# A change to a kernel

A Trainium2 kernel in raw Bass. Each change is traced through the code before it is run; then its result is given, and at the end why.

## The inputs

From the reference program:

~~~python
D_MODEL = 1024
BATCH = 1
SEQ = 256
DEPTH = 2
CTX_LEN = 256
GRID_W = 64
EPS = 1e-6
SSM_WIDTH = 512
SSM_GROUP = 16
SSM_GROUPS = SSM_WIDTH // SSM_GROUP
SSM_STATE = 64
DT_MIN = 0.001
DT_MAX = 0.1
RET_WIDTH = 512
RET_HEADS = 4
RET_HEAD_DIM = RET_WIDTH // RET_HEADS
RET_CHUNK = 128
ROPE_BASE = 10000.0
PEER_HEADS = 8
PEER_NKEYS = 128
PEER_EXPERTS = PEER_NKEYS * PEER_NKEYS
PEER_DKEY = 128
PEER_TOPK = 16
PEER_BLOCK = 128
IN_COLS = SSM_WIDTH + 4 * RET_WIDTH + 2 * D_MODEL
IN_SPLITS = (SSM_WIDTH, SSM_WIDTH + RET_WIDTH, SSM_WIDTH + 2 * RET_WIDTH,
             SSM_WIDTH + 3 * RET_WIDTH, SSM_WIDTH + 4 * RET_WIDTH,
             SSM_WIDTH + 4 * RET_WIDTH + D_MODEL)
kernel_name = "hybrid_s5_retention_peer_diffusion_trunk"
~~~

The reference program's inputs, by name, type and shape:

~~~text
x: float32 [1, 256, 1024]
c: float32 [1, 1024]
ctx: float32 [1, 256, 1024]
c_ctx: float32 [1024]
w_mod: float32 [2, 1024, 6144]
b_mod: float32 [2, 6144]
norm1_g: float32 [2, 1024]
norm2_g: float32 [2, 1024]
w_in: float32 [2, 1024, 4608]
ssm_B_re: float32 [2, 32, 64, 16]
ssm_B_im: float32 [2, 32, 64, 16]
ssm_C_re: float32 [2, 32, 16, 64]
ssm_C_im: float32 [2, 32, 16, 64]
ssm_D: float32 [2, 512]
ssm_lam_re_f: float32 [2, 32, 64]
ssm_lam_im_f: float32 [2, 32, 64]
ssm_log_dt_f: float32 [2, 32]
ssm_lam_re_b: float32 [2, 32, 64]
ssm_lam_im_b: float32 [2, 32, 64]
ssm_log_dt_b: float32 [2, 32]
w_ssm_glu: float32 [2, 512, 2048]
ret_decay_f: float32 [2, 4]
ret_decay_b: float32 [2, 4]
w_ret_up: float32 [2, 512, 1024]
w_out: float32 [2, 1024, 1024]
peer_w_q: float32 [2, 1024, 1024]
peer_sub_keys: float32 [2, 8, 2, 128, 64]
peer_u: float32 [2, 16384, 1024]
peer_v: float32 [2, 16384, 1024]
final_norm_g: float32 [1024]
~~~

## The kernel

This version passes the check below. Parts that the changes do not touch are left out, as marked.

~~~python
import math
from contextlib import ExitStack
import concourse.bass as bass
import numpy as np
from concourse import mybir
P = 128
DM = 1024
KD = DM // P
CTX, SEQ = 256, 256
TL = CTX + SEQ
DEPTH = 2
SSM = 512
NT = 16
CT = SSM // P
RH = 4
# ... lines 16 to 22 stand in the diff
MOD_UNITS = 24
FRONT_UNITS = 6
DIST_UNIT = 1
S5_ITER = 4
MERGE_UNITS, OUT_UNITS, WQ_UNITS = 8, 4, 4
# ... lines 28 to 65 left out
def front_at(l, k):
    return 3 * k if l == 0 else k
# ... lines 68 to 86 left out
    for st in STAGES:
# ... lines 88 to 90 left out
BASE = first_units()
# ... lines 92 to 114 left out
def norms_before(st):
    return [s for s in STAGES if s[0] in ("norm1", "norm2", "final")].index(st)
class Chain:
    def __init__(self, eng, sem):
        self.eng, self.sem, self.n, self.extra = eng, sem, 0, None
    def value(self):
        return self.n if self.extra is None else self.extra + self.n
    def link(self, ins):
        self.mark(ins)
        self.eng.wait_ge(self.sem, self.value())
# ... lines 125 to 132 left out
def build_program(nc, a, until=None):
    stages = STAGES if until is None else STAGES[:until]
    ctx = ExitStack()
    with ctx:
        def sb(name, shape, dt=F32, on=ctx):
            return on.enter_context(nc.sbuf_tensor(name, shape, dt))
        def sem(name):
            return ctx.enter_context(nc.semaphore(name))
        lend = ExitStack()
# ... lines 142 to 147 stand in the diff
        cst = sb("cst", [P, C_N])
# ... lines 149 to 151 left out
        modT = sb("modT", [P, DEPTH, 6, KD, 2])
        gain = sb("gain", [P, DEPTH, 2, KD, 2])
        lend = ExitStack()
# ... lines 155 to 167 stand in the diff
        uT = sb("uT", [P, CT, TL], on=lend)
        lend.close()
        uL = sb("uL", [P, CT, TL], F32R, on=mix)
        vN = sb("vN", [P, TL // P, SSM], on=mix)
# ... lines 172 to 177 stand in the diff
        gL = sb("gL", [P, RH, TL], F32R, on=lend)
        lend.close()
        sb("pj_space", [P, 24, TL], on=mix)
        qT, gT, gsT, grT = pj[:, 0:4, :], pj[:, 4:8, :], pj[:, 8:16, :], pj[:, 16:24, :]
        sub = ExitStack()
# ... lines 183 to 186 left out
        sub = ExitStack()
        sq1 = sb("sq1", [P, KD, TL], on=sub)
        sb("rows_space", [P, 3 * DM], on=sub)
        rs1 = sb("rs1", [P, TL], on=sub)
        sub.close()
        sub = ExitStack()
# ... lines 193 to 195 left out
        phase = sb("phase", [P, NG, 17], on=sub)
# ... lines 197 to 202 stand in the diff
        late = ExitStack()
        mrowL = sb("mrowL", [P, 3 * DM], on=late)
        late.close()
# ... lines 206 to 211 stand in the diff
        sub.close()
        sub = ExitStack()
# ... lines 214 to 220 left out
        sub = ExitStack()
        mL = sb("mL", [P, KD, TL], F32R, on=sub)
        sub.close()
        sub = ExitStack()
# ... lines 225 to 247 left out
        over = ExitStack()
        spill = sb("spill", [P, 2, NK - NEAR, 8], on=over)
        over.close()
        over = ExitStack()
# ... lines 252 to 258 left out
        last_ = ExitStack()
# ... lines 260 to 265 stand in the diff
        rs2 = sb("rs2", [P, 256], on=over)
# ... lines 267 to 270 left out
        sc = sb("sc", [P, 2, NH * 2, NK], on=over)
        sc2 = sb("sc2", [P, 4, NK], on=over)
        cand = sb("cand", [P, 2, CANDS], on=over)
        cand2 = sb("cand2", [P, 2, CANDS], on=over)
        top = sb("top", [P, 2, NH * 2, TOPK], on=over)
# ... lines 276 to 279 left out
        place = sb("place", [P, 2 * NH * TOPK], on=over)
        placei = sb("placei", [P, 2, 2 * NH * TOPK], U32, on=over)
# ... lines 282 to 289 left out
        over = ExitStack()
# ... lines 291 to 293 left out
        over = ExitStack()
# ... lines 295 to 297 left out
        ps = ctx.enter_context(nc.psum_tensor("ps", [P, 8, 512], F32))
# ... lines 299 to 308 left out
        cond_zero, cond_ready, mod_row, mod_col, mod_done = sem("cond_zero"), sem("cond_ready"), sem("mod_row"), sem("mod_col"), sem("mod_done")
# ... lines 310 to 315 left out
        u2_ps, u2_copied, s_ps, s_taken, hx_ready = (
            sem("u2_ps"), sem("u2_copied"), sem("s_ps"), sem("s_taken"), sem("hx_ready"))
        yn_ps, yn_ready, yt_ps = sem("yn_ps"), sem("yn_ready"), sem("yt_ps")
        sq_ready, mean_ready, std_ready, h_ready = sem("sq_ready"), sem("mean_ready"), sem("std_ready"), sem("h_ready")
        h_scaled = sem("h_scaled")
        proj_out = sem("proj_out")
# ... lines 322 to 337 left out
        a_ready, act_ready, w_ready, y_ready, y_col = (
# ... lines 339 to 344 stand in the diff
        rows_ps = sem("rows_ps")
# ... lines 346 to 351 stand in the diff
            return s5p[:, k, :] if k < 6 else s5w[:, k - 6, :]
        def bc_part(u, n, w=1):
            return ring[:, u % RING, n * P:(n + w) * P]
        def arrived(eng, u, i=None, per=0):
            n = 16 * (u // RING + 1)
            eng.wait_ge(unit_in[u % RING], n if i is None else i * (16 * per // RING) + n)
        def unit_used(eng, u, i=None, per=0):
            n = u // RING + 1
            eng.wait_ge(used[u % RING], n if i is None else i * (per // RING) + n)
        def slot(u, k, n):
            return ring[:, u % RING, 0:k * n].rearrange("p (k n) -> p k n", n=n)
# ... lines 363 to 368 stand in the diff
            return (0, TL) if l < DEPTH - 1 else (CTX, TL)
# ... lines 370 to 378 left out
        def _(sp):
            sp.dma_start(cst[:, :], a["consts"]).then_inc(const_in, 16)
            sp.dma_start(par[:, :], a["params"]).then_inc(const_in, 16)
            sp.dma_start(xT[:, :, :], a["x_t"]).then_inc(const_in, 16)
# ... lines 383 to 445 left out
                    def taps(i):
                        n = 4 * l + i
                        sp.wait_ge(kbar_ready, n + 1)
                        scratch = a["k_scratch"][n]
                        sp.dma_start(scratch, kbar[:, :, :]).then_inc(k_out, 16)
                        sp.wait_ge(k_out, 16 * (n + 1))
                        for b in range(T8):
                            src = scratch.rearrange("(j r) g x -> r g j x", j=4)[0:16, :, :, 16 * b:16 * b + P]
                            dst = mk[16 * b:16 * b + 16, :, :].rearrange("p (g j) x -> p g j x", g=2)
                            sp.dma_start(dst, src).then_inc(m_in, 16)
# ... lines 456 to 512 left out
        def _(pool):
# ... lines 514 to 517 left out
            for st in stages:
# ... lines 519 to 546 left out
                elif kind == "experts":
# ... lines 548 to 551 left out
                    mine, other = slice(CTX, TL), slice(0, CTX)
                    pool.wait_ge(a_ready, units_before(st) + NK)
                    pool.dma_start(xT[:, lo_, :], a["x_scratch"][:, lo_, :]).then_inc(x_low_back, 16)
# ... lines 555 to 560 stand in the diff
            def mm(out, w, x, start, stop, **k):
                return pe.matmul(out, w, x, start=start, stop=stop, **k)
# ... lines 563 to 587 left out
            for st in stages:
# ... lines 589 to 602 left out
                elif kind == "front":
                    for k in range(FRONT_UNITS):
                        f = u + front_at(l, k)
                        arrived(pe, f)
# ... lines 607 to 627 stand in the diff
                                mod_row_of(u + late_at(m), EARLY + m, 4 + m % 4, cond0)
                    if l == 0:
                        mod_columns(0, 2, 5, mrowL, 6, 2)
                elif kind == "s5":
                    lo, hi = layer_width(l)
                    w_ = hi - lo
                    pe.wait_ge(proj_out, 18 * l + FRONT_UNITS)
                    def chunks(i):
                        n = 4 * l + i
                        pe.wait_ge(ys_ready, max(n - 1, 0))
                        for g in range(8):
                            for h_ in range(2):
                                rows = unat[:, 8 * i + g, :, :].rearrange("p r c -> p (r c)")
                                last = mm(ps[HALF * (1 - h_):HALF * (1 - h_) + HALF, 7, NC * g:NC * g + NC], rows,
                                          ident[:, h_::2], True, True)
                        last.then_inc(u2_ps, 1)
                    def weights(i, c):
                        n = 4 * l + i
                        pe.wait_ge(q_ready, n + 1)
                        if c == 0:
                            pe.wait_ge(s_taken, n)
                        pe.wait_ge(w_copied, 2 * n + c)
                        for g in range(8):
                            last = pe.transpose(ps[:, 4 + g // 4, (g % 4) * P:(g % 4) * P + P], qk[:, c, g, :], ident)
                        last.then_inc(w_ps, 1)
                    def taps(i):
                        n, v = 4 * l + i, u + 4 * i
                        pe.wait_ge(g_ready, n + 1)
                        pe.wait_ge(yn_ready, n)
                        for g2 in range(2):
                            for pos, at, w, kern in ((0, 16, 112, B_BRE), (7, 128, 16, B_RE), (8, 0, 112, B_FRE)):
                                for c in range(2):
                                    for j in range(4):
                                        g = 4 * g2 + j
                                        b_ = ring[:, v % RING, (kern + c) * P + 16 * g:(kern + c) * P + 16 * g + 32]
                                        o = g2 * 256 + 16 * pos
                                        last = mm(ps[32 * j:32 * j + 32, 6, o:o + w], b_, gk[:, c, g, at:at + w],
                                                  c == 0, c == 1)
                        last.then_inc(k_ps, 1)
# ... lines 667 to 676 left out
                    def read(i):
# ... lines 678 to 680 left out
                        for g in range(4):
                            for k in range(3):
                                for h_ in range(2):
                                    q = 4 * h_ + g
                                    w_, x_ = (u2[:, 0, q, :], mk[:, q, :]) if k == 0 else (hx[:, k - 1, q, :], gk[:, k - 1, q, 0:P])
                                    last = mm(ps[HALF * h_:HALF * h_ + HALF, 6, g * P:g * P + P], w_, x_, k == 0, k == 2)
                        last.then_inc(yn_ps, 1)
                    def columns(i):
                        n = 4 * l + i
                        pe.wait_ge(yn_ready, n + 1)
                        if i + 1 < S5_ITER:
                            pe.wait_ge(u2_copied, n + 2)
                        else:
                            pe.wait_ge(ys_ready, n)
                        for t in range(T8):
                            for h_ in range(2):
                                last = mm(ps[HALF * h_:HALF * h_ + HALF, 7, NC * t:NC * t + NC], ynat[:, t, :],
                                          ident[:, NC * h_:NC * h_ + NC], True, True)
                        last.then_inc(yt_ps, 1)
                    def side(k, i):
                        v = u + 4 * i + 1 + k
                        arrived(pe, v)
# ... lines 703 to 712 stand in the diff
                    weights(0, 0)
                    pe.wait_ge(mod_out, 1)
                    taps(0)
                    weights(0, 1)
                    for i in range(S5_ITER):
                        ahead = i + 1 < S5_ITER
                        drive(i)
                        side(0, i)
                        if l:
                            side(1, i)
                        read(i)
                        if ahead:
# ... lines 725 to 737 stand in the diff
                    for j, src in enumerate((qT, kT)):
# ... lines 739 to 896 left out
                elif kind == "experts":
# ... lines 898 to 903 stand in the diff
                           nil.unsqueeze(1).to_broadcast([P, 2, 256]), True, False)
# ... lines 905 to 909 left out
                    def up(k, i):
                        v = u + k
                        pe.wait_ge(ulo_ready, i * RING + (ub + k + 1))
                        hi, lo_ = ehi[:, k % 2, :], elo[:, v % RING, 0:DM]
# ... lines 914 to 969 left out
        def _(act):
            own = Chain(act, act_own)
            act.wait_ge(const_in, 48)
            def squares(st, sqb, lo, w):
                for k in range(KD):
# ... lines 975 to 978 left out
                    act.activation(sqb[:, k, :], xT[:, k, lo:lo + w], ACT.Square).then_inc(sq_ready, 1)
            def stddev(st, rs, w):
                n = norms_before(st)
                act.wait_ge(mean_ready, n + 1)
                act.activation(rs[:, 0:w], ps[:, mean_bank(st), 0:w], ACT.Sqrt, bias=eps).then_inc(std_ready, 1)
            def shifted(st, dst, w, lo, row):
                n = norms_before(st)
                for k in range(KD):
# ... lines 987 to 995 stand in the diff
                               ).then_inc(cond_ready, 1)
            def mod_rows(u, row, first, n, bank):
                with act.Fori(0, n // RING) as i:
                    for k in range(RING):
                        unit_used(act, u + k, i, RING)
                        act.activation(row[:, bass.ds(i * (256 * RING) + 256 * (first + k), 256)],
                                       ps[:, bank + k, 0:256], ACT.Copy).then_inc(mod_row, 1)
            def merge_high(l, n):
# ... lines 1004 to 1008 left out
                act.activation(mwH[:, n % 2, 0:w], ring[:, v % RING, 0:w], ACT.Copy).then_inc(mwh_ready, 1)
            for st in stages:
                kind, l, h = st
                u = BASE[st]
                if kind == "mod":
# ... lines 1014 to 1022 left out
                    act.activation(sp_(S_COS), sp_(S_T2), ACT.Sin, scale=-1.0,
                                   bias=cst[:, C_HPI:C_HPI + 1]).then_inc(s5_trig, 1)
                    stddev(("norm1", 0, 0), rs1, TL)
                    mod_rows(u, mrow0, 0, EARLY, 0)
                elif kind == "norm1":
# ... lines 1028 to 1034 stand in the diff
                    squares(st, sq2 if kind == "norm2" else sq3, CTX * h, 256)
                    stddev(st, rs2, 256)
# ... lines 1037 to 1042 stand in the diff
                    act.activation(pw[:, 1, :, :], phase[:, :, :], ACT.Sin, scale=TWO_PI_IN)
                    act.activation(pmag, pmag, ACT.Exp)
                    act.activation(r8[:, :], s5p[:, S_LR, l * NG:(l + 1) * NG], ACT.Exp, scale=8.0).then_inc(pow_trig, 1)
                    for k in range(FRONT_UNITS):
                        unit_used(act, u + front_at(l, k))
                        b = 2 * (k % 2)
                        if k < 4:
                            src = ps[:, b:b + 2, :].rearrange("p b (t c) -> p (b t) c", c=256)
                            if k < 2:
                                dst = unat[:, 16 * k:16 * k + 16, :, :].rearrange("p g r c -> p r g c")
                                src = src.rearrange("p r (g c) -> p r g c", c=16)
                            else:
# ... lines 1055 to 1066 stand in the diff
                elif kind == "s5":
                    lo, hi = layer_width(l)
                    w_ = hi - lo
                    def tables(i):
# ... lines 1071 to 1075 left out
                        act.activation(cos, cos, ACT.Sin, scale=-TWO_PI_IN,
                                       bias=cst[:, C_HPI:C_HPI + 1])
                        act.activation(tab[:, 1, :, :].rearrange("p g (a b) -> p (g a) b", b=16), phase[:, :, 0:16], ACT.Sin, scale=TWO_PI_IN
                                       ).then_inc(table_ready, 1)
                    def weights_out(i, c):
                        n = 4 * l + i
                        act.wait_ge(w_ps, 2 * n + c + 1)
                        act.activation(wk[:, c, :, :].rearrange("p g x -> p (g x)"),
                                       ps[:, 4:6, :].rearrange("p b x -> p (b x)"), ACT.Copy).then_inc(w_copied, 1)
                    def taps_out(i):
                        n = 4 * l + i
                        act.wait_ge(k_ps, n + 1)
                        act.wait_ge(k_out, 16 * n)
                        src = ps[:, 6, :].rearrange("p (g x) -> p g x", g=2)[:, :, 0:240]
                        act.activation(kbar[:, :, :], src, ACT.Copy).then_inc(k_copied, 1)
                    def chunks_out(i):
                        n = 4 * l + i
                        act.wait_ge(u2_ps, n + 1)
# ... lines 1094 to 1103 left out
                    def columns_out(i):
                        n = 4 * l + i
                        act.wait_ge(yt_ps, n + 1)
                        act.activation(uT[:, i, :].rearrange("p (c t) -> p c t", t=T8),
                                       ps[:, 7, :].rearrange("p (t c) -> p c t", t=T8), ACT.Copy).then_inc(ys_ready, 1)
                    def side_out(k, i):
                        unit_used(act, u + 4 * i + 1 + k)
# ... lines 1111 to 1120 stand in the diff
# ... lines 1121 to 1124 left out
                        if ahead:
                            chunks_out(i + 1)
# ... lines 1127 to 1138 stand in the diff
                    act.wait_ge(decay_arg, l + 1)
# ... lines 1140 to 1146 left out
                    act.activation(ugH[:, 0:CT, lo:hi], uT[:, :, lo:hi], ACT.Copy).then_inc(uh_ready, 1)
                    for n in range(2):
                        merge_high(l, n)
                    act.wait_ge(proj_out, 18 * (l + 1))
                    act.activation(gT[:, :, lo:hi], gT[:, :, lo:hi], ACT.Silu).then_inc(gates_on, 1)
                    def copied(hd):
                        act.wait_ge(o_ps, l * RH + hd + 1)
                        act.activation(oT[:, hd, lo:hi], ps[:, 6 + hd % 2, lo:hi], ACT.Copy).then_inc(o_copied, 1)
                    def squared(half):
                        act.wait_ge(o_copied, RH * l + 2 * half + 2)
                        s_ = slice(2 * half, 2 * half + 2)
                        act.activation(osq[:, s_, lo:hi], oT[:, s_, lo:hi], ACT.Square).then_inc(osq_ready, 1)
# ... lines 1159 to 1250 left out
                    def columns(n):
                        count(act, gate_ps, gb + n + 2)
                        b, m = 4 + n % 4, n // 2
                        src = ps[:, b:b + 2, :].rearrange("p b (t n) -> p n b t", n=NK)
                        if l:
                            dst = gate[:, :, 4 * n:4 * n + 8].rearrange("p n (b t) -> p n b t", b=2)
                            act.activation(dst, src, ACT.Copy).then_inc(gate_ready, 2)
                        else:
                            near, far = gate[:, m, :, :], spill[:, m % 2, :, :]
                            act.activation(near.rearrange("p n (b t) -> p n b t", b=2), src[:, 0:NEAR, :, :], ACT.Copy)
                            if m >= 2:
                                act.wait_ge(spill_out[m % 2], 16 * (m // 2))
                            act.activation(far.rearrange("p n (b t) -> p n b t", b=2), src[:, NEAR:NK, :, :], ACT.Copy
                                           ).then_inc(gate_ready, 2)
# ... lines 1265 to 1276 left out
                elif kind == "experts":
# ... lines 1278 to 1320 left out
                    for tb in (0,) if l else (0, 2):
                        act.activation(yout[:, tb, :], ps[:, 2 * tb:2 * tb + 2, :], ACT.Copy).then_inc(y_copied, 1)
        @block.vector
        def _(dve):
# ... lines 1325 to 1330 left out
            def inverted(st, rs, w):
                dve.wait_ge(std_ready, norms_before(st) + 1)
                link(v.reciprocal(rs[:, 0:w], rs[:, 0:w]))
            def normed(st, rs, w, dst, lo, gains, done):
                if st != ("norm1", 0, 0):
                    inverted(st, rs, w)
                for k in range(KD):
# ... lines 1338 to 1344 stand in the diff
                dve.wait_ge(mod_col, n_done)
                b = par[:, N_BMOD + 48 * l + KD * s0:N_BMOD + 48 * l + KD * s1].unsqueeze(2).to_broadcast([P, KD * (s1 - s0), 2])
                last = v.tensor_tensor(modT[:, l, s0:s1, :, :].rearrange("p s k c -> p (s k) c"),
                                       src.rearrange("p (a c) -> p a c", c=2), b, ALU.add)
                for n in range(2):
                    if s0 <= 3 * n + 1 < s1:
                        link(last)
                        g = par[:, N_G + 16 * l + 8 * n:N_G + 16 * l + 8 * n + 8].unsqueeze(2).to_broadcast([P, 8, 2])
                        link(v.tensor_scalar(gain[:, l, n, :, :], modT[:, l, 3 * n + 1, :, :], 1.0, None, ALU.add))
# ... lines 1354 to 1359 stand in the diff
                v.tensor_tensor(elo[:, r, 0:w], ring[:, r, 0:w], mwH[:, n % 2, 0:w].bitcast(F32), ALU.subtract).then_inc(mwl_ready, 1)
            for st in stages:
                kind, l, h = st
# ... lines 1363 to 1369 stand in the diff
                    v.tensor_tensor(sp_(S_LR), lr, sp_(S_DT), ALU.mult)
# ... lines 1371 to 1398 left out
                    link(v.tensor_tensor(sp_(S_T0), sp_(S_T0), sp_(S_T1), ALU.subtract))
                    link(v.tensor_tensor(sp_(S_BI), sp_(S_T0), sp_(S_T2), ALU.mult))
# ... lines 1401 to 1408 stand in the diff
                    h2 = peer_tiles(l)[0]
                    t_, w = (slice(0, 192), 192) if l else (slice(0, 256), 256) if h else (slice(256, 384), P)
# ... lines 1411 to 1414 left out
                elif kind == "front":
                    lanes = slice(l * NG, (l + 1) * NG)
                    kk = cst[:, C_POW:C_POW + 17].unsqueeze(1).to_broadcast([P, NG, 17])
                    wide = lambda k: s5p[:, k, lanes].unsqueeze(2).to_broadcast([P, NG, 17])
# ... lines 1419 to 1435 left out
                    v.tensor_tensor(x2, pr, bi, ALU.mult)
# ... lines 1437 to 1442 stand in the diff
                    dve.wait_ge(mcst_in, 16 * (l + 1))
# ... lines 1444 to 1544 left out
                    for i in range(S5_ITER):
# ... lines 1546 to 1557 stand in the diff
                    dist = slot(u, 4, 512)
                    arrived(dve, u)
# ... lines 1560 to 1569 left out
                    for j, src in enumerate((qT, kT)):
# ... lines 1571 to 1576 left out
                        v.tensor_tensor(src[:, :, CTX:TL], src[:, :, CTX:TL], oT[:, :, 0:256], ALU.add).then_inc(roped, 1)
# ... lines 1578 to 1610 left out
                    for half in range(2):
                        s_ = slice(2 * half, 2 * half + 2)
                        dve.wait_ge(gh_ready, 2 * l + half + 1)
                        v.tensor_tensor(gL[:, s_, lo:hi], gT[:, s_, lo:hi], ugH[:, CT + 2 * half:CT + 2 * half + 2, lo:hi].bitcast(F32),
                                        ALU.subtract).then_inc(gl_ready, 1)
                elif kind == "merge":
                    lo, hi = layer_width(l)
                    w_ = hi - lo
                    def m_low(j):
                        dve.wait_ge(mh_ready, KD * l + j + 1)
                        v.tensor_tensor(mL[:, j, 0:w_], mT[:, j, 0:w_], mH[:, j, 0:w_].bitcast(F32), ALU.subtract).then_inc(ml_ready, 1)
                    dve.wait_ge(gates_on, 2 * l + 2)
                    for j in range(MERGE_UNITS):
# ... lines 1624 to 1628 left out
                        v.tensor_tensor(mT[:, j, 0:w_], mt1[:, j % 2, 0:w_], mt2[:, j % 2, 0:w_], ALU.add).then_inc(m_ready, 1)
                        merge_low(l, j + 2)
# ... lines 1631 to 1636 stand in the diff
                            merge_low(l, MERGE_UNITS + j + 2)
# ... lines 1638 to 1645 left out
                elif kind == "route":
# ... lines 1647 to 1650 left out
                    for hd in range(NH + 1):
# ... lines 1652 to 1668 left out
                        link(last)
# ... lines 1670 to 1682 stand in the diff
                    link(v.tensor_copy(g3, b3[:, :, 0:1].to_broadcast([P, 2 * NH, TOPK])))
                    v.tensor_tensor(b3, b3, g3, ALU.subtract).then_inc(exp_in, 1)
                    v.tensor_copy(topf[:, :, :, :, :].rearrange("p s k t h -> p (t h) s k"),
                                  topi[:, :, :, :].rearrange("p t (h s) k -> p (t h) s k", s=2))
# ... lines 1687 to 1699 stand in the diff
                        last = v.tensor_tensor(eq[:, :, 0:k, c], rank[:, :, c].unsqueeze(2).to_broadcast([P, 2, k, hw]),
                                               nth[:, 0:k, c].unsqueeze(1).to_broadcast([P, 2, k, hw]), ALU.is_equal)
# ... lines 1702 to 1709 left out
                    for s_ in range(2):
                        early = eq[:, s_, 0:TOPK // 2, 0:hw].rearrange("p k (j m) -> p k j m", j=TOPK // 2)
                        part = tops[:, TOPK * s_:TOPK * s_ + TOPK // 2]
# ... lines 1713 to 1872 left out
        at = (t // GRID_W if d < 64 else t % GRID_W).astype(np.float32) * freqs[d % 32]
# ... lines 1874 to 1949 left out
~~~

## The check

Each version is built for the chip and then run in the instruction-level simulator with its race detector on. The run must end, and the outputs must be finite and agree with the reference within bounds. A version can fail by a data race, a semaphore race, a deadlock, NaN or inf, wrong values, a read of memory that it has not written, or a refusal by the build. The simulator fills memory that was never written with NaN and refuses most reads of bytes that still belong to an earlier tile.

## Change 1, to the kernel above

~~~diff
--- before.py
+++ after.py
@@ -16,7 +16,8 @@
 GRID_W = 64
 EPS = 1e-6
 NH, NK, TOPK = 8, 128, 16
-CANDS = TOPK + (TOPK - 1) * TOPK // 2
+CAND_ROWS = ((0, 1, 16, 0), (1, 4, 8, 16), (4, 8, 4, 40), (8, 16, 1, 56))
+CANDS = 64
 HALF = 64
 RING = 4
 SLOT = 2048
@@ -142,6 +143,9 @@
         xT = sb("xT", [P, KD, TL], on=lend)
         lend.close()
         lend = ExitStack()
+        hLo0 = sb("hLo0", [P, KD, TL], F32R, on=lend)
+        lend.close()
+        lend = ExitStack()
         hot = sb("hot", [P, 4, 2, 4, P], on=lend)
         lend.close()
         ehi = sb("ehi", [P, 4, DM], F32R)
@@ -155,13 +159,15 @@
         ring = sb("ring", [P, RING, SLOT], on=lend)
         lend.close()
         elo = sb("elo", [P, RING, SLOT], F32R)
-        zeros = sb("zeros", [P, P])
         mix = ExitStack()
         mcst = sb("mcst", [P, M_N], on=mix)
         cond0 = sb("cond0", [P, KD, 32], on=mix)
         mcol = sb("mcol", [P, 48], on=mix)
         lend = ExitStack()
         hT = sb("hT", [P, KD, TL], on=lend)
+        lend.close()
+        lend = ExitStack()
+        hHi = sb("hHi", [P, KD, TL], F32R, on=lend)
         lend.close()
         ugH = sb("ugH", [P, 2 * CT, TL], F32R, on=mix)
         lend = ExitStack()
@@ -172,6 +178,10 @@
         kT = sb("kT", [P, RH, TL], on=mix)
         lend = ExitStack()
         pj = sb("pj", [P, 24, TL], on=lend)
+        lend.close()
+        lend = ExitStack()
+        sb("w_space", [P, 16, TL], on=lend)
+        wX = sb("wX", [P, 2, SLOT], F32R, on=lend)
         lend.close()
         lend = ExitStack()
         sb("q_space", [P, RH, TL], on=lend)
@@ -197,6 +207,12 @@
         tab = sb("tab", [P, 2, 8, NC], on=sub)
         qk = sb("qk", [P, 2, 8, P], on=sub)
         gk = sb("gk", [P, 2, 8, 9 * 16], on=sub)
+        lend = ExitStack()
+        hs1 = sb("hs1", [P, KD, TL], on=lend)
+        lend.close()
+        lend = ExitStack()
+        hLo1 = sb("hLo1", [P, KD, TL], F32R, on=lend)
+        lend.close()
         wk = sb("wk", [P, 2, 8, P], on=sub)
         kbar = sb("kbar", [P, 2, 240], on=sub)
         mk = sb("mk", [P, 8, P], on=sub)
@@ -206,6 +222,7 @@
         u2 = sb("u2", [P, 2, 8, NC], on=sub)
         gst = sb("gst", [P, 2, 8, NC], on=sub)
         hx = sb("hx", [P, 2, 8, NC], on=sub)
+        wA = sb("wA", [P, SLOT], F32R, on=sub)
         unat = pj[:, 20:24, :].rearrange("p a b -> p (a b)").rearrange("p (g r c) -> p g r c", r=4, c=16)
         ynat = gst[:, 1, :, :].rearrange("p g c -> p (g c)").rearrange("p (t c) -> p t c", t=T8)
         pmag = tab[:, :, :, :].rearrange("p a g c -> p (a g c)")[:, 0:NG * 17].rearrange("p (a b) -> p a b", b=17)
@@ -260,6 +277,7 @@
         gateA = sb("gateA", [P, 384 // 8, NEAR, 8], on=last_)
         last_.close()
         gateB = sb("gateB", [P, NK, 192], on=over)
+        zeros = sb("zeros", [P, P], on=over)
         over.close()
         over = ExitStack()
         sq2 = sb("sq2", [P, KD, 256], on=over)
@@ -339,6 +357,10 @@
             sem("a_ready"), sem("act_ready"), sem("w_ready"), sem("y_ready"), sem("y_col"))
         gidx_ready, dot_ready, gw_ready, acc_done = sem("gidx_ready"), sem("dot_ready"), sem("gw_ready"), sem("acc_done")
         acc_zero = sem("acc_zero")
+        zero_ready = sem("zero_ready")
+        lo_ready, fwh_ready, fwl_ready, swh_ready, swl_ready = (
+            sem("lo_ready"), sem("fwh_ready"), sem("fwl_ready"), sem("swh_ready"), sem("swl_ready"))
+        h_rebuilt, x_again = sem("h_rebuilt"), sem("x_again")
         gate_back = sem("gate_back")
         spill_out = [sem(f"spill_out{b}") for b in range(2)]
         gather_in = [sem(f"gather_in{b}") for b in range(2)]
@@ -346,6 +368,7 @@
         y_copied, h2d_ready, shift_in = sem("y_copied"), sem("h2d_ready"), sem("shift_in")
         fin_ready = sem("fin_ready")
         ident = cst[:, C_ID:C_ID + P]
+        hL = pj[:, 0:KD, 0:CTX]
         iota = cst[:, C_IOTA:C_IOTA + P]
         eps = cst[:, C_EPS:C_EPS + 1]
         def sp_(k):
@@ -363,6 +386,14 @@
         CREDIT = {s.name: n for s, n in ((mod_row, 4), (gate_ready, 4), (gate_ps, 4), (w_ready, 2))}
         def count(eng, s, n):
             eng.wait_ge(s, n + CREDIT[s.name])
+        def scaled(l, k, s):
+            return (hs1 if l else xT)[:, k, s]
+        def low_part(l, k, s):
+            return (hLo1 if l else hLo0)[:, k, s]
+        def front_high_at(k):
+            return wA[:, :] if k % 2 else wX[:, 0, :]
+        def side_high_at(n):
+            return wA[:, :] if n % 2 else wX[:, n // 10, :]
         def merge_width(n):
             return 12 * P if n < MERGE_UNITS else SLOT
         def layer_width(l):
@@ -555,6 +586,13 @@
                     pool.wait_ge(y_ready, l + 1)
                     pool.dma_start(xT[:, up_, mine], a["x_scratch"][:, up_, mine]).then_inc(x_half_back, 16)
                     pool.dma_start(xT[:, up_, other], a["x_scratch"][:, up_, other]).then_inc(x_back, 16)
+                elif kind == "front" and l:
+                    pool.wait_ge(lo_ready, KD * (l + 1))
+                    pool.tensor_tensor(hL, hHi[:, :, CTX:TL].bitcast(F32), hLo1[:, :, CTX:TL].bitcast(F32),
+                                       ALU.add).then_inc(h_rebuilt, 1)
+                elif kind == "ret" and l == 0:
+                    pool.wait_ge(proj_out, 18)
+                    pool.dma_start(xT[:, :, :], a["x_t"]).then_inc(x_again, 16)
         @block.tensor
         def _(pe):
             pe.wait_ge(const_in, 48)
@@ -607,21 +645,40 @@
                         if k >= 2:
                             pe.wait_ge(proj_out, 18 * l + k - 1)
                         b = 2 * (k % 2)
-                        w = slot(f, 2 * KD, P)
+                        high, low = front_high_at(k), elo[:, f % RING, :]
+                        pe.wait_ge(fwh_ready, FRONT_UNITS * l + k + 1)
                         if k < 4:
-                            wide = slot(f, KD, 256)
-                            for t in range(TL // P):
-                                for c in range(KD):
-                                    if k + t == 0:
-                                        pe.wait_ge(h_ready, KD * norms_before(("norm1", l, 0)) + c + 1)
-                                    rows = (hT[:, c, 3 - t:TL:4]
-                                            if k < 2 else hT[:, c, t * P:(t + 1) * P])
-                                    last = mm(ps[:, b + t // 2, (t % 2) * 256:(t % 2) * 256 + 256],
-                                              rows, wide[:, c, :], c == 0, c == KD - 1)
+                            def token_rows(part, t, c):
+                                s = slice(3 - t, TL, 4) if k < 2 else slice(t * P, (t + 1) * P)
+                                x = hHi[:, c, s] if part < 2 else low_part(l, c, s)
+                                w = (low if part == 1 else high)[:, c * 256:c * 256 + 256]
+                                o = ps[:, (0, 1, 6, 7)[t], 0:256] if k == 0 else ps[:, b + t // 2, (t % 2) * 256:(t % 2) * 256 + 256]
+                                return mm(o, x, w, part + c == 0, part == 2 and c == KD - 1)
+                            if k == 0:
+                                for part in range(3):
+                                    if part == 1:
+                                        pe.wait_ge(fwl_ready, FRONT_UNITS * l + 1)
+                                    for c in range(KD):
+                                        if part == 0:
+                                            pe.wait_ge(h_ready, KD * norms_before(("norm1", l, 0)) + c + 1)
+                                        if part == 2:
+                                            pe.wait_ge(lo_ready, KD * l + c + 1)
+                                        for t in range(TL // P):
+                                            last = token_rows(part, t, c)
+                            else:
+                                pe.wait_ge(fwl_ready, FRONT_UNITS * l + k + 1)
+                                for t in range(TL // P):
+                                    for part in range(3):
+                                        for c in range(KD):
+                                            last = token_rows(part, t, c)
                         else:
+                            pe.wait_ge(fwl_ready, FRONT_UNITS * l + k + 1)
                             for j in range(2):
                                 for c in range(KD):
-                                    last = mm(ps[:, b + j, :], w[:, j * KD + c, :], hT[:, c, :], c == 0, c == KD - 1)
+                                    s_ = slice((j * KD + c) * P, (j * KD + c + 1) * P)
+                                    mm(ps[:, b + j, :], high[:, s_], hHi[:, c, :], c == 0, False)
+                                    mm(ps[:, b + j, :], low[:, s_], hHi[:, c, :], False, False)
+                                    last = mm(ps[:, b + j, :], high[:, s_], low_part(l, c, slice(0, TL)), False, c == KD - 1)
                         last.then_inc(used[f % RING], 1)
                         if l == 0:
                             for m in (2 * k, 2 * k + 1):
@@ -703,10 +760,21 @@
                         pe.wait_ge(proj_out, 18 * l + FRONT_UNITS + 3 * i + max(k - 1, 0))
                         b = 2 * (k % 2)
                         w = slot(v, 2 * KD, P)
+                        if l:
+                            pe.wait_ge(h_rebuilt, 1)
+                        else:
+                            pe.wait_ge(swl_ready, 3 * i + k + 1)
                         for j in range(2):
                             for c in range(KD):
-                                last = mm(ps[:, b + j, 0:w_], w[:, j * KD + c, :], hT[:, c, lo:hi],
-                                          c == 0, c == KD - 1)
+                                if l:
+                                    last = mm(ps[:, b + j, 0:w_], w[:, j * KD + c, :], hL[:, c, :],
+                                              c == 0, c == KD - 1)
+                                else:
+                                    high, low = side_high_at(3 * i + k), elo[:, v % RING, :]
+                                    s_ = slice((j * KD + c) * P, (j * KD + c + 1) * P)
+                                    mm(ps[:, b + j, :], high[:, s_], hHi[:, c, :], c == 0, False)
+                                    mm(ps[:, b + j, :], low[:, s_], hHi[:, c, :], False, False)
+                                    last = mm(ps[:, b + j, :], high[:, s_], hLo0[:, c, :], False, c == KD - 1)
                         last.then_inc(used[v % RING], 1)
                     chunks(0)
                     arrived(pe, u)
@@ -725,13 +793,19 @@
                             chunks(i + 1)
                         if not l:
                             side(1, i)
-                        columns(i)
                         if ahead:
                             arrived(pe, u + 4 * (i + 1))
+                        if ahead and not l:
+                            weights(i + 1, 0)
+                        columns(i)
+                        if ahead and l:
                             weights(i + 1, 0)
                             taps(i + 1)
+                        if ahead:
                             weights(i + 1, 1)
                         side(2, i)
+                        if ahead and not l:
+                            taps(i + 1)
                 elif kind == "ret":
                     lo = layer_width(l)[0]
                     pe.wait_ge(proj_out, 18 * (l + 1))
@@ -898,6 +972,7 @@
                     ub, tiles, D = units_before(st), (dense_tokens(l) + P - 1) // P, dense_tokens(l)
                     h2, _, _, _, wh, wl = peer_tiles(l)
                     pe.wait_ge(pick_col, routes_by(l))
+                    pe.wait_ge(zero_ready, l + 1)
                     nil = zeros[:, :].bitcast(BF16)
                     def clear(b):
                         mm(ps[:, b, :].rearrange("p (a n) -> p a n", a=2), nil[:, 0:P],
@@ -987,9 +1062,19 @@
                     act.wait_ge(h_scaled, KD * n + k + 1)
                     for hf in range(w // 256):
                         side = hf if w > 256 else lo // CTX
-                        d = dst[:, k, hf * 256:hf * 256 + 256]
-                        last = act.activation(d, d, ACT.Identity, bias=modT[:, st[1], row, k, side:side + 1])
+                        s = slice(hf * 256, hf * 256 + 256)
+                        d = dst[:, k, s]
+                        src = d if row else scaled(st[1], k, s)
+                        last = act.activation(d, src, ACT.Identity, bias=modT[:, st[1], row, k, side:side + 1])
                     last.then_inc(h_ready, 1)
+            def front_high(l, k):
+                f = BASE[("front", l, 0)] + front_at(l, k)
+                arrived(act, f)
+                act.activation(front_high_at(k), ring[:, f % RING, :], ACT.Copy).then_inc(fwh_ready, 1)
+            def side_high(n):
+                v = BASE[("s5", 0, 0)] + 4 * (n // 3) + 1 + n % 3
+                arrived(act, v)
+                act.activation(side_high_at(n), ring[:, v % RING, :], ACT.Copy).then_inc(swh_ready, 1)
             def filled(cond, n):
                 act.wait_ge(cond_zero, n)
                 act.activation(cond[:, :, 0:2], par[:, N_C:N_C + 16].rearrange("p (k b) -> p k b", b=2), ACT.Copy
@@ -1028,7 +1113,11 @@
                     if l:
                         squares(st, sq1, 0, TL)
                         stddev(st, rs1, TL)
-                    shifted(st, hT, TL, 0, 0)
+                    else:
+                        front_high(l, 0)
+                    shifted(st, hHi, TL, 0, 0)
+                    if l:
+                        front_high(l, 0)
                 elif st == ("norm2", 0, 0):
                     pass
                 elif kind == "norm2" or kind == "final":
@@ -1037,6 +1126,7 @@
                     if kind == "norm2":
                         shifted(st, h2T, 256, CTX * h, 3)
                 elif kind == "front":
+                    front_high(l, 1)
                     act.wait_ge(pow_arg, l + 1)
                     own.link(act.activation(pw[:, 0, :, :], phase[:, :, :], ACT.Abs))
                     act.activation(pw[:, 0, :, :], pw[:, 0, :, :], ACT.Sin, scale=-TWO_PI_IN, bias=cst[:, C_HPI:C_HPI + 1])
@@ -1055,12 +1145,19 @@
                                 dst = vN[:, :, (k - 2) * 256:(k - 1) * 256]
                         else:
                             dst, src = kT[:, 2 * k - 8:2 * k - 6, :], ps[:, b:b + 2, :]
-                        act.activation(dst, src, ACT.Copy).then_inc(proj_out, 1)
+                        if k == 0:
+                            act.activation(dst[:, 0:2, :, :], ps[:, 0:2, 0:256].rearrange("p r (g c) -> p r g c", c=16), ACT.Copy)
+                            act.activation(dst[:, 2:4, :, :], ps[:, 6:8, 0:256].rearrange("p r (g c) -> p r g c", c=16), ACT.Copy
+                                           ).then_inc(proj_out, 1)
+                        else:
+                            act.activation(dst, src, ACT.Copy).then_inc(proj_out, 1)
                         if l == 0:
                             for m in (2 * k, 2 * k + 1):
                                 unit_used(act, u + late_at(m))
                                 act.activation(mrowL[:, 256 * m:256 * m + 256], ps[:, 4 + m % 4, 0:256], ACT.Copy
                                                ).then_inc(mod_row, 1)
+                        if k + 2 < FRONT_UNITS:
+                            front_high(l, k + 2)
                     if l == 0:
                         act.wait_ge(mod_col, 2)
                         act.activation(mcol[:, :], ps[:, 6, 2 * 2 * KD:2 * 5 * KD], ACT.Copy).then_inc(mod_out, 1)
@@ -1111,10 +1208,18 @@
                         b = 2 * (k % 2)
                         act.activation(pj[:, 6 * i + 2 * k:6 * i + 2 * k + 2, lo:hi], ps[:, b:b + 2, 0:w_],
                                        ACT.Copy).then_inc(proj_out, 1)
+                        n = 3 * i + k + 2
+                        if not l and n < 12:
+                            if n == 10:
+                                act.wait_ge(u2_ps, 4)
+                            side_high(n)
                     chunks_out(0)
                     weights_out(0, 0)
                     taps_out(0)
                     weights_out(0, 1)
+                    if not l:
+                        side_high(0)
+                        side_high(1)
                     tables(0)
                     for i in range(S5_ITER):
                         ahead = i + 1 < S5_ITER
@@ -1127,12 +1232,17 @@
                             tables(i + 1)
                         if not l:
                             side_out(1, i)
+                        if ahead and not l:
+                            weights_out(i + 1, 0)
                         columns_out(i)
-                        if ahead:
+                        if ahead and l:
                             weights_out(i + 1, 0)
                             taps_out(i + 1)
+                        if ahead:
                             weights_out(i + 1, 1)
                         side_out(2, i)
+                        if ahead and not l:
+                            taps_out(i + 1)
                 elif kind == "ret":
                     lo, hi = layer_width(l)
                     dist = slot(u, 4, 512)
@@ -1338,7 +1448,8 @@
                     for hf in range(w // 256):
                         side = hf if w > 256 else lo // CTX
                         s_ = slice(hf * 256, hf * 256 + 256)
-                        last = v.scalar_tensor_tensor(dst[:, k, s_], xT[:, k, lo + hf * 256:lo + hf * 256 + 256],
+                        d = dst[:, k, s_] if dst is not None else scaled(st[1], k, s_)
+                        last = v.scalar_tensor_tensor(d, xT[:, k, lo + hf * 256:lo + hf * 256 + 256],
                                                       gains(k, side), rs[:, s_], ALU.mult, ALU.mult)
                     last.then_inc(done, 1)
             def mod_tables(l, s0, s1, src, n_done):
@@ -1354,6 +1465,14 @@
                         last = v.tensor_tensor(gain[:, l, n, :, :], gain[:, l, n, :, :], g, ALU.mult)
                 last.then_inc(mod_done, 1)
                 dve.wait_ge(mod_done, n_done)
+            def front_low(l, k):
+                r = (BASE[("front", l, 0)] + front_at(l, k)) % RING
+                dve.wait_ge(fwh_ready, FRONT_UNITS * l + k + 1)
+                v.tensor_tensor(elo[:, r, :], ring[:, r, :], front_high_at(k).bitcast(F32), ALU.subtract).then_inc(fwl_ready, 1)
+            def side_low(n):
+                r = (BASE[("s5", 0, 0)] + 4 * (n // 3) + 1 + n % 3) % RING
+                dve.wait_ge(swh_ready, n + 1)
+                v.tensor_tensor(elo[:, r, :], ring[:, r, :], side_high_at(n).bitcast(F32), ALU.subtract).then_inc(swl_ready, 1)
             def merge_low(l, n):
                 r, w = (BASE[("merge", l, 0)] + n) % RING, merge_width(n)
                 dve.wait_ge(mwh_ready, (MERGE_UNITS + OUT_UNITS) * l + n + 1)
@@ -1363,7 +1482,6 @@
                 u = BASE[st]
                 if kind == "mod":
                     v.memset(cond0[:, :, :], 0.0).then_inc(cond_zero, 1)
-                    v.memset(zeros[:, :], 0.0)
                     lr, li = par[:, N_LAM:N_LAM + 64], par[:, N_LAM + 64:N_LAM + 128]
                     dve.wait_ge(s5_lam, 1)
                     link(v.tensor_tensor(sp_(S_TH), li, sp_(S_DT), ALU.mult))
@@ -1401,8 +1519,19 @@
                     inverted(("norm1", 0, 0), rs1, TL)
                     mod_tables(0, 0, 2, ps[:, 4, 0:4 * KD], 1)
                 elif kind == "norm1":
-                    normed(st, rs1, TL, hT, 0, lambda k, s: gain[:, l, 0, k, s:s + 1], h_scaled)
+                    normed(st, rs1, TL, None, 0, lambda k, s: gain[:, l, 0, k, s:s + 1], h_scaled)
+                    front_low(l, 0)
+                    for k in range(KD):
+                        dve.wait_ge(h_ready, KD * norms_before(st) + k + 1)
+                        for side in range(2):
+                            s_ = slice(256 * side, 256 * side + 256)
+                            last = v.scalar_tensor_tensor(low_part(l, k, s_), scaled(l, k, s_), modT[:, l, 0, k, side:side + 1],
+                                                          hHi[:, k, s_].bitcast(F32), ALU.add, ALU.subtract)
+                        last.then_inc(lo_ready, 1)
+                    front_low(l, 1)
                 elif kind == "norm2":
+                    if h:
+                        v.memset(zeros[:, :], 0.0).then_inc(zero_ready, 1)
                     if st != ("norm2", 0, 0):
                         normed(st, rs2, 256, h2T, CTX * h, lambda k, s: gain[:, l, 1, k, s:s + 1], h_scaled)
                     dve.wait_ge(h_ready, KD * (norms_before(st) + 1))
@@ -1437,6 +1566,8 @@
                     link(v.tensor_tensor(x3, pi, br, ALU.mult))
                     v.tensor_tensor(pr, x0, x1, ALU.subtract)
                     link(v.tensor_tensor(pi, x2, x3, ALU.add))
+                    for k in range(2, FRONT_UNITS):
+                        front_low(l, k)
                 elif kind == "s5":
                     lo, hi = layer_width(l)
                     w_ = hi - lo
@@ -1546,12 +1677,19 @@
                         ahead, early = i + 1 < S5_ITER, l > 0 and i > 0
                         if ahead and early:
                             kernel_in(i + 1)
+                        if not l:
+                            side_low(3 * i)
                         states(i)
+                        if not l:
+                            side_low(3 * i + 1)
                         if ahead:
                             phases(i + 1)
                             if not early:
                                 kernel_in(i + 1)
                             kernel_out(i + 1)
+                        if not l:
+                            side_low(3 * i + 2)
+                        if ahead:
                             skip(i + 1)
                 elif kind == "ret":
                     lo, hi = layer_width(l)
@@ -1631,6 +1769,8 @@
                         if j:
                             m_low(j - 1)
                     m_low(MERGE_UNITS - 1)
+                    if l == 0:
+                        dve.wait_ge(x_again, 16)
                     for j in range(OUT_UNITS):
                         unit_used(dve, u + MERGE_UNITS + j)
                         if j + 2 < OUT_UNITS:
@@ -1670,13 +1810,13 @@
                         for _a, t_, i_, o_ in K + S:
                             last = v.max_index(i_[:, 8:16], t_[:, 8:16], o_)
                         if key:
-                            for tb in range(2):
-                                one, two = top[:, tb, 2 * hd, :], top[:, tb, 2 * hd + 1, :]
-                                v.tensor_scalar(cand[:, tb, 0:TOPK], two, one[:, 0:1], None, ALU.add)
+                            one, two = top[:, :, 2 * hd, :], top[:, :, 2 * hd + 1, :]
+                            for r0, r1, cols, at in CAND_ROWS:
+                                n_, shape = (r1 - r0) * cols, [P, 2, r1 - r0, cols]
                                 last = v.tensor_tensor(
-                                    cand[:, tb, TOPK:CANDS].rearrange("p (a b) -> p a b", b=8),
-                                    one[:, 1:TOPK].unsqueeze(2).to_broadcast([P, TOPK - 1, 8]),
-                                    two[:, 0:8].unsqueeze(1).to_broadcast([P, TOPK - 1, 8]), ALU.add)
+                                    cand[:, :, at:at + n_].rearrange("p t (a b) -> p t a b", b=cols),
+                                    one[:, :, r0:r1].unsqueeze(3).to_broadcast(shape),
+                                    two[:, :, 0:cols].unsqueeze(2).to_broadcast(shape), ALU.add)
                         link(last)
                     b3 = best[:, :, :, :].rearrange("p t h k -> p (t h) k")
                     g3 = place[:, :].rearrange("p (t k) -> p t k", k=TOPK)
@@ -1687,13 +1827,20 @@
                     dve.wait_ge(exp_in, p + 1)
                     link(v.tensor_copy(place[:, :].rearrange("p (k t h) -> p t k h", t=2, k=TOPK),
                                        besti[:, :, :, :].rearrange("p t h k -> p t k h")))
-                    link(v.tensor_scalar(placei[:, 0, :], place[:, :], -8.0, 0.0, ALU.add, ALU.max))
-                    link(v.tensor_scalar(placei[:, 1, :], placei[:, 0, :], 3, None, ALU.logical_shift_right))
                     ra, rb = rank[:, 0, :], rank[:, 1, :]
-                    link(v.tensor_copy(ra, placei[:, 1, :]))
-                    v.tensor_scalar(rb, ra, 1.0, -8.0, ALU.min, ALU.mult)
-                    link(v.scalar_tensor_tensor(place[:, :], ra, -8.0, place[:, :], ALU.mult, ALU.add))
-                    link(v.tensor_tensor(rb, rb, place[:, :], ALU.add))
+                    v.tensor_scalar(placei[:, 0, :], place[:, :], -8.0, 0.0, ALU.add, ALU.max)
+                    link(v.tensor_scalar(placei[:, 1, :], place[:, :], -24.0, 0.0, ALU.add, ALU.max))
+                    v.tensor_scalar(placei[:, 0, :], placei[:, 0, :], 3, None, ALU.logical_shift_right)
+                    link(v.tensor_scalar(placei[:, 1, :], placei[:, 1, :], 2, None, ALU.logical_shift_right))
+                    link(v.tensor_tensor(ra, placei[:, 0, :], placei[:, 1, :], ALU.max))
+                    link(v.scalar_tensor_tensor(ra, place[:, :], -48.0, ra, ALU.add, ALU.max))
+                    w0, w1 = sc[:, 0, 0:2, :].rearrange("p a n -> p (a n)"), sc[:, 0, 2:4, :].rearrange("p a n -> p (a n)")
+                    v.tensor_scalar(w0, ra, 8.0, 8.0, ALU.mult, ALU.add)
+                    link(v.tensor_scalar(w1, ra, 4.0, 24.0, ALU.mult, ALU.add))
+                    link(v.scalar_tensor_tensor(w0, ra, 16.0, w0, ALU.mult, ALU.min))
+                    link(v.scalar_tensor_tensor(w1, ra, 48.0, w1, ALU.add, ALU.min))
+                    link(v.tensor_tensor(w0, w0, w1, ALU.min))
+                    link(v.tensor_tensor(rb, place[:, :], w0, ALU.subtract))
                     hw = NH * TOPK
                     dve.wait_ge(nth_ready, l + 1)
                     for k, c in ((TOPK // 2, slice(0, hw)), (TOPK, slice(hw, 2 * hw))):
~~~

### Trace

1. Hunks in order.
   - `CAND_ROWS` and `CANDS` 136 → 64.
   - New overlays `hLo0` (on `xT`), `hHi` (on `hT`), `wX` (pj planes 16..23), `hs1`, `hLo1` (after `gk`), `wA` (in `sub`). `zeros` moves behind `gateB`.
   - New semaphores `zero_ready`, `lo_ready`, `fwh_ready`, `fwl_ready`, `swh_ready`, `swl_ready`, `h_rebuilt`, `x_again`.
   - Pool: rebuilds `hL` for layer 1 and reloads `xT` in ret 0.
   - PE: front uses three-term F32R products, with unit 0 in banks 0, 1, 6, 7. Layer-0 sides do likewise, and taps and weights are reordered. Experts wait `zero_ready`.
   - ACT: `front_high`, `side_high`, split unit-0 copy, reordered s5.
   - DVE: scaled into `xT`/`hs1`, low parts, `front_low`, `side_low`, `zeros` memset, `x_again` wait, candidate build and decode.

2. Candidates: rows (0,1)×16 at 0, 3×8 at 16, 4×4 at 40, 8×1 at 56, which ends at 64. Could a top-16 pair fall outside? Pair (a,b) needs (a+1)(b+1) ≤ 16, giving widths 16,8,5,4,3,2,2,2,1.... All are covered. The operands `[P,2,n,cols]` have three free dims, as the kept `eq` operation does.

3. Decode, by numbers. p=15: shifts give 0 and 0, p−48<0, row 0. p=23: (15>>3)=1, row 1. p=39: 31>>3=3, 15>>2=3, row 3. p=44: 4 and 5, row 5. p=55: 5, 7 and 7, row 7. p=63: 6, 9 and 15, row 15. The start is min(16r, 8r+8, 4r+24, r+48): r=0→0, 1→16, 3→32, 4→40, 5→44, 8→56, 15→63. The column is p minus that, which is right. Each dependent pair sits behind a `link`, and an unlinked operation is followed by a linked one on the same strict FIFO. The scratch `sc[:, 0, 0:4, :]` is 2×256 wide as needed; whether ACT may already refill `sc` is in left-out lines.

4. Layer-0 h: DVE scales `xT` in place, ACT writes `hHi` from it and increments `h_ready`, DVE waits `h_ready` and writes `hLo0` over the same bytes, element for element. PE waits `lo_ready` per c. `xT` returns under `pool.wait_ge(proj_out, 18)`, when front and side products have been evacuated, and the merge waits `x_again` 16. This is ordered.

5. Weights: `elo` takes the space that `ring` gave back with `lend.close()`, so `front_low` subtracts in place, as `merge_low` does. `tensor_tensor` has no 2-port mode, so equal addresses are safe. PE waits `fwl_ready` before reading `elo`, and its `used` increment therefore follows ACT's and DVE's reads of the slot. `front_high(l, k+2)` follows ACT's `unit_used` for unit k, so `wX[0]`/`wA` are free.

6. Sides: n even uses `wX[:, n // 10]`, so n=0..8 use planes 16..19 and n=10 uses planes 20..23, which hold `unat`. `act.wait_ge(u2_ps, 4)` covers the last `chunks`. n=8 writes planes 16,17 only after its own `unit_used`. n=10 and 11 write 20..23 after unit 10 is used. No overlap in time.

7. Layer-1 `hL` is pj planes 0..7, columns 0:256, while layer 1 sides write columns 256:512. GpSimd reads only SBUF, after `lo_ready` 16. `hs1` starts after `gk`, and whether it reaches `rs1` depends on three left-out tiles. `zeros` sits behind `gateB`; whether `gateA` reaches it depends on `NEAR`, left out.

8. s5 waits, i=0, layer 0. PE `side(2,0)` needs `swl_ready` 3, given by `side_low(2)` after `kernel_out(1)`; `taps(1)` comes after. The DVE `skip(1)` stands after `side_low(2)`, so a wait of `skip` on the taps closes. ACT `side_out(2,0)` calls `side_high(4)`, which needs unit u+6 loaded before `taps_out(1)`. SP's order of that load against its own `taps(1)`, which waits `kbar_ready`, is left out; if taps came first this would hang. It stays open.

9. PSUM of front unit 0. New: `ps[:, (0, 1, 6, 7)[t], 0:256] if k == 0`. The four interleaved groups each hold a bank of their own, so no `first_mm` clears another's bits. ACT reads `ps[:, 6:8, 0:256]`, then increments `proj_out` to 1. Who next writes banks 6 and 7? In layer 0, `mod_row_of(u + late_at(m), EARLY + m, 4 + m % 4, cond0)`: k=0 uses m=0,1, banks 4,5; k=1 uses m=2,3, banks 6,7.

10. Is m=2 ordered behind that ACT read? PE at k=1 waits:
    - `arrived(pe, u+3)`: a ring load, gated by an older `used`.
    - `proj_out` only `if k >= 2`, so none.
    - `fwh_ready` 2: from `front_high(l, 1)`, which ACT runs before the k=0 copy.
    - `fwl_ready` 2: from `front_low(l, 1)` at the end of DVE's norm1.

    None follows the ACT copy. At k=2 `proj_out` ≥ 1 arrives, but m=2 and m=3 are already issued.

11. Could `mod_row_of` hold it? Its body is left out. A four-bank rotation with `CREDIT` 4 on `mod_row` asks row EARLY+2 only for rows through EARLY−2, all from the mod stage. ACT posts `mod_row` for m=0 after the unit-0 copy, so only a stricter wait would order it. A load of a later ring slot waits PE's own `used`, not ACT. Before the change banks 6 and 7 were not read by any front copy, so nothing printed supplies the order.

12. Consequence: PE's m=2 row into bank 6, columns 0:256, and ACT's read of the same bytes are unordered. The PSUM page of the Trainium skill says a TensorE write and a ScalarE read on one bank and quadrant collide without arbitration. Normally unit 1's 96 matmuls separate them, so the values would likely be right, but the race detector looks for order.

13. Weighing. The arithmetic, the overlays and the weight ring hold where printed. The unordered reuse of banks 6 and 7 in layer 0 is met early, in the front stage, on every schedule unless the unseen `mod_row_of` waits more than a bank rotation needs. The SP order in step 8 and the unseen sizes are weaker suspicions, met later. The forecast is a data race on PSUM bank 6.

Verdict before the run: it fails with a data race (chance of passing: 40 in 100).

### Result

The version failed with a data race.

~~~text
PsumBankConflict: PSUM bank conflict (core 0): PE WRITE(ps) and the earlier Activation READ(ps) both use PSUM bank 6, partitions 0-31, and nothing orders them: the earlier instruction is Activation instruction #50 and engine PE is only synchronized with Activation instructions through #43.
Prior Instruction I-8525 : ACT Activation out=[dt.float32@pj_set+10272:[[12288, 128], [16, 2], [64, 16], [1, 16]]] in=[dt.float32@ps_set+3072:[[4096, 128], [512, 2], [1, 256]], 0, 1, 0] func=ActivationFunctionType.Copy  update:S[proj_out]++1
Current Instruction I-2607 :  PE Matmult wait:S[mod_row]>=11 out=[dt.float32@ps_set+3072:[[4096, 32], [1, 256]]] in=[dt.float32@ring_set:[[8192, 128], [1, 256]], dt.float32@cond0_set:[[256, 128], [1, 32]]] start_tensor_calc=True stop_tensor_calc=False tile_size=(128, 32) tile_position=(0, 0) 
~~~

## Trying a fix

Steps 9 to 12 found it: I-2607 is the m=2 row in bank 6; its `mod_row` wait for 11 reaches Activation #43, not #50, I-8525. `proj_out` 1 must precede that row. Likewise, `weights_out` reuses `hLo1` bytes as `wk` with no printed order after Pool's read: `h_rebuilt` supplies it.

~~~diff
--- before.py
+++ after.py
@@ -682,4 +682,6 @@
                         last.then_inc(used[f % RING], 1)
                         if l == 0:
+                            if k == 1:
+                                pe.wait_ge(proj_out, 1)
                             for m in (2 * k, 2 * k + 1):
                                 mod_row_of(u + late_at(m), EARLY + m, 4 + m % 4, cond0)
@@ -690,4 +692,6 @@
                     w_ = hi - lo
                     pe.wait_ge(proj_out, 18 * l + FRONT_UNITS)
+                    if l:
+                        pe.wait_ge(h_rebuilt, 1)
                     def chunks(i):
                         n = 4 * l + i
~~~

The unit-0 copies post `proj_out` 1 after both reads of banks 6 and 7, so the m=2 and m=3 rows follow them. ACT reaches those copies without needing either row, and Pool's rebuild needs only `lo_ready` 16, so neither wait should close a cycle. The remaining risk is what the early failure hid: the left-out SP order against `taps(1)`, and the unseen overlay sizes. Chance of passing: 70 in 100.

The patched version passed the check.

The run confirms that the two waits together end the race and close no cycle in the simulator; the patched version was not run on a chip. The `proj_out` wait cures the reported fault. The note before the patch is wrong that the `mod_row` wait for 11 reaches Activation #43. That wait counts only early rows, which ACT copies before norm1. Counting the printed ACT instructions back from #50, #43 is `front_high(0, 1)`, whose `fwh_ready` 2 PE waits for before unit 1's products. The `h_rebuilt` hunk was tested by no run alone. It gives up the overlap of Pool's rebuild with PE's first layer-1 S5 work and makes the later wait in `side` redundant. A wait in ACT before `chunks_out(0)` might be narrower, but parts of layer 1's S5 stage are left out.

## Why change 1 failed

The rule comes from the message and the PSUM page: two engines on one bank and quadrant need an order. The passing kernel's front used banks 0 to 3, so its late rows in banks 4 to 7 met no read of a front projection. A chip is exposed too: the page says such a collision is not arbitrated and corrupts data, and a row landing first would overwrite the projection. The timing there was not run.

The trace in hindsight. The forecast was right. Steps 9 to 11 decided it: the new read of banks 6 and 7, rows m=2,3 into the same banks, and no `proj_out` wait at k=1. The message bears out the row bound of step 11, as `mod_row` 11 less the `CREDIT` of 4 is seven rows, through index 6, and EARLY−2 is 6 when 8 rows are early, which `mod_columns(0, 2, 5, mrowL, 6, 2)` implies by starting the late rows of 256 at the third block of 1024. That step rested on left-out code for the body of `mod_row_of` and the ring loads; "engine PE is only synchronized with Activation instructions through #43" settles both.

Step 12 counts unit 1's 96 matmuls rightly but is unsupported in "so the values would likely be right": ACT's copy also stands behind `act.wait_ge(pow_arg, l + 1)` and its activations, so the 96 matmuls promise no margin.

Step 7 left untested that layer 1's `wk` covers `hLo1` while Pool reads it, so step 13 is too sure that the overlays "hold where printed": the printed allocations start `wk` where `hLo1` starts, and nothing printed in the failing version orders ACT's layer-1 `weights_out` behind Pool's rebuild. In the patched version PE waits for `h_rebuilt` before the layer-1 chunks, and ACT's `u2_ps` and `w_ps` waits carry that order on. This has no part in the reported race, and no run reported the overlay. The left-out SP order in step 8 and the sizes in step 7 did no harm in the patched version's simulator run.

To carry over. When a change gives a matmul group PSUM banks that another producer on PE rotates through, find the next write to each bank and check that some wait before it is ordered after the evacuating copy. The copy's own semaphore does this, as would one that ACT posts on a later activation; that producer's older credit count alone does not.
